# A change to a kernel

A Trainium2 kernel in raw Bass. Each change is traced through the code before it is run; then its result is given, and at the end why.

## The inputs

From the reference program:

~~~python
D_MODEL = 1024
BATCH = 1
SEQ = 2048
DEPTH = 1
DEC_BATCH = 8
DEC_SEQ = 16
PAST_LEN = 512
CHUNK = 64
HEAD_DIM = 64
N_FOX_HEADS = 8
FOX_WIDTH = N_FOX_HEADS * HEAD_DIM
SSM_CH_PER_GROUP = 16
SSM_GROUPS = 16
SSM_WIDTH = SSM_GROUPS * SSM_CH_PER_GROUP
SSM_STATE = 64
N_MEM_HEADS = 4
MEM_WIDTH = N_MEM_HEADS * HEAD_DIM
N_MEM = 256
MIX_WIDTH = FOX_WIDTH + SSM_WIDTH + MEM_WIDTH
Q_BLOCK = 128
EPS = 1e-6
IN_SIZES = (FOX_WIDTH, FOX_WIDTH, FOX_WIDTH, FOX_WIDTH, N_FOX_HEADS, SSM_WIDTH, SSM_WIDTH, MEM_WIDTH, MEM_WIDTH)
IN_COLS = 4 * FOX_WIDTH + N_FOX_HEADS + 2 * SSM_WIDTH + 2 * MEM_WIDTH
kernel_name = "hybrid_fox_s5_memory_stream_step"
~~~

The reference program's inputs, by name, type and shape:

~~~text
x_prompt: float32 [1, 2048, 1024]
x_sample: float32 [8, 16, 1024]
mem_prompt: float32 [1, 256, 1024]
cache_fox_k: float32 [1, 8, 512, 8, 64]
cache_fox_v: float32 [1, 8, 512, 8, 64]
cache_fox_logf: float32 [1, 8, 512, 8]
state_ssm_re: float32 [1, 8, 16, 64]
state_ssm_im: float32 [1, 8, 16, 64]
cache_mem_k: float32 [1, 8, 256, 4, 64]
cache_mem_v: float32 [1, 8, 256, 4, 64]
norm_g: float32 [1, 1024]
w_in: float32 [1, 1024, 3080]
b_forget: float32 [1, 8]
fox_q_norm: float32 [1, 64]
fox_k_norm: float32 [1, 64]
ssm_a_re: float32 [1, 16, 64]
ssm_a_im: float32 [1, 16, 64]
ssm_log_dt: float32 [1, 16]
ssm_b_re: float32 [1, 16, 64, 16]
ssm_b_im: float32 [1, 16, 64, 16]
ssm_c_re: float32 [1, 16, 16, 64]
ssm_c_im: float32 [1, 16, 16, 64]
ssm_d: float32 [1, 16, 16]
w_glu: float32 [1, 256, 256]
b_glu: float32 [1, 256]
mem_norm: float32 [1, 1024]
w_mem_kv: float32 [1, 1024, 512]
mem_q_norm: float32 [1, 64]
mem_k_norm: float32 [1, 64]
w_out: float32 [1, 1024, 1024]
~~~

## The kernel

This version passes the check below. Parts that the changes do not touch are left out, as marked.

~~~python
from contextlib import ExitStack
import numpy as np
import concourse.bass as bass
from concourse import mybir
P = 128
D_MODEL = 1024
KC = D_MODEL // P
SEQ = 2048
DEC_BATCH = 8
DEC_SEQ = 16
TOKENS = SEQ + DEC_BATCH * DEC_SEQ
TILES = TOKENS // P
PROMPT_TILES = SEQ // P
PAST = 512
HD = 64
FOX_HEADS = 8
FOX = FOX_HEADS * HD
GROUPS = 16
CH = 16
SSM = GROUPS * CH
STATE = 64
MEM_HEADS = 4
MEM = MEM_HEADS * HD
N_MEM = 256
# ... lines 25 to 38 left out
AX = mybir.AxisListType
class Place:
    def __init__(self, nc, stack, prefix):
        self.nc, self.stack, self.prefix, self.sems = nc, stack, prefix, []
        stack.callback(self.clear)
# ... lines 44 to 47 left out
    def sb(self, name, shape, dt=F32):
        return self.stack.enter_context(self.nc.sbuf_tensor(f"{self.prefix}_{name}", shape, dt))
    def ps(self, name, shape, dt=F32):
        return self.stack.enter_context(self.nc.psum_tensor(f"{self.prefix}_{name}", shape, dt))
    def sem(self, name):
        self.sems.append(self.nc.alloc_semaphore(name=f"{self.prefix}_{name}"))
        return self.sems[-1]
def fl(ap):
    return ap.bitcast(F32)
# ... lines 57 to 64 left out
MEM_TILE = TILES
PARTS = ((0, 3), (3, 6), (6, 8))
class Room:
    def __init__(self, ap):
        self.ap, self.at = ap, 0
# ... lines 70 to 81 left out
        tiles = [PROMPT_TILES] + list(range(PROMPT_TILES)) if p != "memkv" else [MEM_TILE, MEM_TILE + 1]
# ... lines 83 to 88 left out
def projection_order(items, visits, behind, beside):
    order = [("weights_in", 0), ("x", 0), ("weights", 0, 0), ("weights", 0, 1), ("weights", 0, 2)]
    behind = list(behind)
    n_of = [sum(1 for w in visits[:v] if w[0] == p) for v, (p, _, _) in enumerate(visits)]
    def slot(v):
        if behind and v >= behind[0][0]:
            order.extend(behind.pop(0)[1])
    for v, (p, t, j) in enumerate(visits):
        first = v == 0 or visits[v - 1][0] != p
        last = v + 1 == len(visits) or visits[v + 1][0] != p
        for part in range(3):
# ... lines 100 to 120 left out
    for _, steps in behind:
        order.extend(steps)
    return order
class Slots:
    def __init__(self):
        self.steps = {}
# ... lines 127 to 146 left out
    at = 0
# ... lines 148 to 225 left out
def sample_steps(s, start):
# ... lines 227 to 232 left out
    for b in range(DEC_BATCH):
        at = start + 6 + PERIOD * b
# ... lines 235 to 245 left out
        s.put(at + 11, "smp_probs_read", b)
        s.put(at + 11, "smp_turn_rest", b)
        s.put(at + 12, "smp_rest_read", b)
        s.put(at + 13, "smp_values", b)
# ... lines 250 to 256 stand in the diff
    pass_start = {p: next(v for v, x in enumerate(visits) if x[0] == p) for p in PASSES}
    prep, main = state_steps()
    behind = [(3, s) for s in prep]
    behind += [(pass_start["keys"] + (1 if n < 5 else 2), s) for n, s in enumerate(main)]
# ... lines 261 to 269 left out
    order = projection_order(items, visits, behind, beside)
    def upto(v, passes, each=1):
        return sum(each if isinstance(each, int) else each[p] for p, _, _ in visits[:max(v + 1, 0)] if p in passes)
# ... lines 273 to 301 left out
    NX = sum(1 for p, _, _ in items if p == "state")
    def turned_loads(j):
        return sum(1 for i in range(NX, j + 1) if i % 3 == j % 3)
    def natural(v):
        p, t, _ = visits[v]
# ... lines 307 to 324 left out
        return sum(len(natural_of[w]) for w in range(v + 1) if w % 2 == b)
    def turned_stored_upto(v, b):
        return sum(1 for w in range(v + 1) if w % 2 == b and visits[w][0] in HEADS)
    L = 16
    PAIRS = GROUPS // 2
    NB = SEQ // L
# ... lines 331 to 337 left out
    RE, IM = 0, 1
# ... lines 339 to 343 left out
    KT = PAST // P
    HP, MP = FOX_HEADS // 2, MEM_HEADS // 2
    MROWS = MEM_HEADS * T
    KEYS = PAST + T
    with ExitStack() as stack:
# ... lines 349 to 355 stand in the diff
        xs = a.sb("xs", [P, 3, 2, KC, P], F32R)
        x_turned = a.sb("x_turned", [P, 2, D_MODEL])
        turned = x_turned[:, :, :].rearrange("p u (h t) -> p u h t", t=P)
        work = a.sb("work", [P, D_MODEL])
        sq, qn = work[:, 0:FOX], work[:, FOX:2 * FOX]
        parts = a.sb("parts", [P, 2, FOX_HEADS, 2 * HD])
# ... lines 362 to 367 left out
        bias = a.sb("bias", [P, FOX_HEADS])
# ... lines 369 to 373 left out
        s_const, s_norm, s_gain = a.sem("const"), a.sem("norm"), a.sem("gains")
# ... lines 375 to 383 left out
        s_tr, s_tev = a.sem("turned"), a.sem("turned_read")
# ... lines 385 to 387 left out
        r.at = 17152 + 4352
# ... lines 389 to 397 left out
        scan, before = r.take(2, PAIRS, NBS, at=scan_at), r.take(2, PAIRS, NBS, at=scan_at + 2 * PAIRS * NBS)
# ... lines 399 to 402 left out
        dt, decay, theta, turns, ang, ang2, mag, cos, sin, den, rden, am1, zr, zi, x1, x2 = (
# ... lines 404 to 436 left out
        kc, vc, mk, mv = r.take(KT, FOX), r.take(KT, FOX), r.take(N_MEM // P, MEM), r.take(N_MEM // P, MEM)
# ... lines 438 to 440 left out
        top, negmax, dens, rdens, mneg, mden, mrden = (r.take(2) for _ in range(7))
        probs, mprobs = r.take(KEYS), r.take(N_MEM, rows=MROWS)
        pt, ptn, mpt = r.take(KT, P), r.take(P), r.take(2, MROWS)
# ... lines 444 to 446 left out
        t_ps, s_ps, n_ps = b_ps[0:2], b_ps[2], tr_ps[1][:, :, :].rearrange("p c t -> p (c t)")
# ... lines 448 to 461 left out
        def _(sp):
            for what, *n in order:
# ... lines 464 to 484 left out
                if what == "parameters":
                    with nc.allow_non_contiguous_dma(reason="parameters: a thousand words each"):
# ... lines 487 to 497 left out
                        if n[0] == 2:
                            for k, c in enumerate((I["ssm_c_re"], I["ssm_c_im"])):
                                for twice in range(2):
                                    sp.dma_start(craw[:, k, :, twice, :],
                                                 c[0].rearrange("(i g) p n -> (g p) i n", i=2)).then_inc(s_load, 16)
                        if n[0] == 3:
                            sp.dma_start(skip.rearrange("q g p -> q (g p)"),
                                         I["ssm_d"][0].rearrange("g p -> (g p)").partition_broadcast(CH)).then_inc(s_load, 16)
                            for k, h in enumerate((I["state_ssm_re"], I["state_ssm_im"])):
                                sp.dma_start(hraw[:, k, :], h[0].rearrange("b (g r) n -> (b g) (r n)", r=2)).then_inc(s_load, 16)
                if what == "early_in":
# ... lines 509 to 515 stand in the diff
                    qa, ka, qb, kb = (fl(x[:, :]) for x in K.first_head)
                    dst, src = ((qa[:, :], D.q[0, :, 0:SEQ]), (ka[0:HD, :], D.k[0, 0:HD, 0:SEQ]),
                                (ka[HD:P, :], D.k[0, 0:HD, 0:SEQ]), (qb[0:HD, :], D.q[0, 0:HD, 0:SEQ]),
                                (kb[0:HD, :], D.k[0, HD:P, 0:SEQ]), (kb[ROW_C:ROW_C + 2, :], D.decay[:, 0, :]))[k]
# ... lines 520 to 529 left out
                if what == "turned_in" and n[0] >= NX:
# ... lines 531 to 536 left out
                    first = next(i for i in range(NX) if items[i][1] == t)
# ... lines 538 to 549 left out
                if what == "turn" and visits[n[0]][0] in HEADS:
                    v = n[0]
                    p, t, _ = visits[v]
# ... lines 553 to 664 left out
        def _(pe):
# ... lines 666 to 1455 left out
        def _(pool):
            G = nc.gpsimd
# ... lines 1458 to 1468 left out
            for what, *n in order:
# ... lines 1470 to 1478 left out
                if what == "first" and visits[n[0]][0] in HEADS:
                    v = n[0]
                    p, t, _ = visits[v]
# ... lines 1482 to 1490 left out
                if what == "s5_toep_zero":
                    pool.wait_ge(s_sg, 16)
                    G.memset(toep, 0.0).then_inc(s_zeroed, 1)
                if what == "decay_in":
                    s5_done(pool)
                    G.memset(tri, -1.0).then_inc(s_ones, 1)
                    G.memset(ones, -1.0).then_inc(s_ones, 1)
                    G.memset(sones, 1.0).then_inc(s_ones, 1)
                    pool.wait_ge(s_ones, 3)
                    G.affine_select(out=tri, in_=tri, compare_op=ALU.is_ge, fill=0.0,
                                    base=0, pattern=[[1, P]], channel_multiplier=-1).then_inc(s_ones, 2)
                if what == "early_fill":
# ... lines 1503 to 1513 stand in the diff
                    for x in (vn, dec, qblk, mqblk, ptn):
                        G.memset(x, 0.0).then_inc(s_zero, 1)
                    G.memset(sel, 0.0).then_inc(s_zero, 1)
                    G.memset(rep[:, :, :], 0.0).then_inc(s_zero, 1)
                    pool.wait_ge(s_zero, 7)
                    G.affine_select(out=sel, in_=sel, compare_op=ALU.not_equal, fill=1.0, base=0,
# ... lines 1520 to 1647 stand in the diff
            load(fl(qb[h][0:HD, :]), D.q[head, 0:HD, 0:SEQ])
            load(fl(kb[h][0:HD, :]), D.k[head, HD:P, 0:SEQ])
            load(fl(kb[h][ROW_C:ROW_C + 2, :]), D.decay[:, head, :])
        def load_values(sp, head):
            h, i = head % 2, head // 2
# ... lines 1653 to 1677 stand in the diff
                sp.dma_start(K.w_raw[:, c, :], w_out[c * P:(c + 1) * P, :]).then_inc(K.s_w[c], 16)
            for h in range(FOX_HEADS):
                sp.dma_start(D.fox[SEQ:, h * HD:(h + 1) * HD].rearrange("(b t) d -> b t d", t=DEC_SEQ),
                             D.wide[:, h * DEC_SEQ:(h + 1) * DEC_SEQ, h * HD:(h + 1) * HD]).then_inc(s_gather, 16)
            for h in range(MEM_HEADS):
                sp.dma_start(D.mem[SEQ:, h * HD:(h + 1) * HD].rearrange("(b t) d -> b t d", t=DEC_SEQ),
# ... lines 1684 to 1688 left out
            for head in range(FOX_HEADS - 2, FOX_HEADS):
                store(sp, head)
            sp.wait_ge(s_gather, 16 * (FOX_HEADS + MEM_HEADS))
            for c in range(KC):
                sp.wait_ge(K.s_w[c], 16)
            for h in range(2):
# ... lines 1695 to 1862 stand in the diff
        a = Place(nc, stack, "out")
        w_hi, w_lo = a.sb("w_hi", [P, KC, D_MODEL], F32R), a.sb("w_lo", [P, KC, D_MODEL], F32R)
        s_wh, s_wl = a.sem("w_hi"), a.sem("w_lo")
        x, ssm = a.sb("x", [P, 2, D_MODEL]), a.sb("ssm", [P, 2, KS, P])
        fox, mem = a.sb("fox", [P, 2, 2, FOX]), a.sb("mem", [P, 2, 2, MEM])
# ... lines 1868 to 1872 left out
        s_in, s_store = ([a.sem(f"{k}{i}") for i in range(2)] for k in ("in", "stored"))
# ... lines 1874 to 1876 left out
        LOADS = 5
        block = stack.enter_context(nc.Block())
        PARTS = ((0, 4), (6, 8), (4, 6))
        def tiles(eng, body):
# ... lines 1881 to 1887 left out
        def rows(array, sample, t):
# ... lines 1889 to 1892 left out
        def _(sp):
# ... lines 1894 to 1923 left out
        def _(pool):
# ... lines 1925 to 1931 left out
        def _(pe):
            pe.sem_inc(s_xt, 4)
            def turn(t, u):
# ... lines 1935 to 1957 left out
        def _(act):
            def split(t, u):
# ... lines 1960 to 1976 left out
        def _(dve):
            def split(t, u):
# ... lines 1979 to 2000 left out
    K, D = Names(), Names()
# ... lines 2002 to 2005 left out
        D.q, D.k = scratch("q", (FOX_HEADS, P, TOKENS)), scratch("k", (FOX_HEADS, P, TOKENS))
        D.mq, D.mk = scratch("mq", (MEM_HEADS, P, TOKENS)), scratch("mk", (MEM_HEADS, P, N_MEM))
        D.q_s, D.mq_s = scratch("q_s", (P, FOX)), scratch("mq_s", (P, MEM))
        D.decay, D.decay_s = scratch("decay", (2, FOX_HEADS, SEQ)), scratch("decay_s", (DEC_BATCH, FOX_HEADS, PAST + DEC_SEQ))
        D.fox_gate, D.mem_gate = scratch("fox_gate", (TOKENS, FOX)), scratch("mem_gate", (TOKENS, MEM))
        D.fox, D.mem = scratch("fox", (TOKENS, FOX)), scratch("mem", (TOKENS, MEM))
        D.wide, D.mwide = scratch("wide", (DEC_BATCH, P, FOX)), scratch("mwide", (DEC_BATCH, MEM_HEADS * DEC_SEQ, MEM))
        D.ssm = scratch("ssm", (SSM, TOKENS))
        D.xt, D.sg = scratch("xt", (TILES + 2, P, 2, KC, P)), scratch("sg", (P, 2, 8, TOKENS // 8))
        D.ssm_in, D.ssm_out = scratch("ssm_in", (8, SSM, TOKENS // 8)), scratch("ssm_out", (8, SSM, TOKENS // 8))
        x, xs = I["x_prompt"].rearrange("b s d -> (b s) d"), I["x_sample"].rearrange("b s d -> (b s) d")
        D.x, D.xs = x, xs
        D.y = O["y_prompt"].rearrange("b s d -> (b s) d")
        D.ys = O["y_sample"].rearrange("b s d -> (b s) d")
        D.cache_k = I["cache_fox_k"][0].rearrange("b t h d -> b t (h d)")
        D.cache_v = I["cache_fox_v"][0].rearrange("b t h d -> b t (h d)")
        D.cache_mk = I["cache_mem_k"][0].rearrange("b t h d -> b t (h d)")
        D.cache_mv = I["cache_mem_v"][0].rearrange("b t h d -> b t (h d)")
        D.cache_logf = I["cache_fox_logf"][0]
        D.o_k = O["fox_k_prompt"].rearrange("l b t h d -> (l b t) (h d)")
        D.o_v = O["fox_v_prompt"].rearrange("l b t h d -> (l b t) (h d)")
        D.o_k_s = O["fox_k_sample"].rearrange("l b t h d -> (l b t) (h d)")
        D.o_v_s = O["fox_v_sample"].rearrange("l b t h d -> (l b t) (h d)")
        D.o_logf = O["fox_logf_prompt"].rearrange("l b t h -> (l b t) h")
        D.o_logf_s = O["fox_logf_sample"].rearrange("l b t h -> (l b t) h")
        D.o_mk = O["mem_k_prompt"].rearrange("l b t h d -> (l b t) (h d)")
        D.o_mv = O["mem_v_prompt"].rearrange("l b t h d -> (l b t) (h d)")
        mem = I["mem_prompt"].rearrange("b s d -> (b s) d")
# ... lines 2034 to 2037 left out
        D.rows_of = rows_of
        K.ident, K.identb, K.causal = a.sb("ident", [P, P]), a.sb("identb", [P, P], BF16), a.sb("causal", [P, P], BF16)
        K.neghalf, K.one = a.sb("neghalf", [P, FOX_HEADS]), a.sb("one", [P, 1])
        K.logits = a.sb("logits", [P, TILES * FOX_HEADS])
        K.place = a
        K.s_early, K.s_early_fill = a.sem("early"), a.sem("early_fill")
# ... lines 2044 to 2074 left out
~~~

## The check

Each version is built for the chip and then run in the instruction-level simulator with its race detector on. The run must end, and the outputs must be finite and agree with the reference within bounds. A version can fail by a data race, a semaphore race, a deadlock, NaN or inf, wrong values, a read of memory that it has not written, or a refusal by the build. The simulator fills memory that was never written with NaN and refuses most reads of bytes that still belong to an earlier tile.

## Change 1, to the kernel above

~~~diff
--- before.py
+++ after.py
@@ -250,7 +250,7 @@
         s.put(at + 14, "smp_out", b)
         s.put(at + 15, "smp_values_in", b + 1)
         s.put(at + 15, "smp_store", b)
-ROW_C, ROW_MAX = HD, 96
+ROW_C = HD
 def before_attention(nc, K, D, I, O):
     items, visits = projection_visits()
     NV = len(visits)
@@ -349,7 +349,7 @@
         a = Place(nc, stack, "in")
         with ExitStack() as mixer:
             s5_room = Place(nc, mixer, "s5").sb("room", [P, ROOM])
-        K.first_head = [K.place.sb(k, [n, SEQ], F32R) for k, n in (("qa", P), ("ka", P), ("qb", ROW_MAX + 1), ("kb", ROW_MAX + 1))]
+        K.first_head = [K.place.sb(k, [n, SEQ], F32R) for k, n in (("qa", P), ("ka", P), ("qb", ROW_C + 2), ("kb", ROW_C + 2))]
         late_room = a.sb("late", [P, ROOM - 4 * SEQ])
         wh, wl = a.sb("wh", [P, KC, WIDE], F32R), a.sb("wl", [P, KC, WIDE], F32R)
         raw = a.sb("raw", [P, KC, WIDE])
@@ -509,7 +509,7 @@
                     k = n[0]
                     if k == 0:
                         s5_done(sp)
-                        sp.wait_ge(K.s_early_fill, 4)
+                        sp.wait_ge(K.s_early_fill, 1)
                         for b in range(2):
                             sp.wait_ge(s_tout[b], 16 * turned_stored_upto(pass_start["memkv"] - 1, b))
                         sp.wait_ge(s_decay, 16 * 2)
@@ -1503,11 +1503,7 @@
                     s5_done(pool)
                     pool.wait_ge(s_hr, heads_upto(NV - 1))
                     pool.wait_ge(s_sel, 4)
-                    _, _, qb, kb = (fl(x[:, :]) for x in K.first_head)
-                    G.memset(kb[ROW_C:ROW_MAX, :], 0.0).then_inc(K.s_early_fill, 1)
-                    G.memset(kb[ROW_MAX:ROW_MAX + 1, :], 1.0).then_inc(K.s_early_fill, 1)
-                    G.memset(qb[ROW_C:ROW_MAX, :], 0.0).then_inc(K.s_early_fill, 1)
-                    pool.wait_ge(K.s_early_fill, 3)
+                    qb = fl(K.first_head[2][:, :])
                     G.memset(qb[ROW_C:ROW_C + 2, :], 1.0).then_inc(K.s_early_fill, 1)
                 if what == "smp_fill":
                     s5_done(pool)
@@ -1520,128 +1516,139 @@
                                     pattern=[[-1, FOX_HEADS], [0, T]], channel_multiplier=1).then_inc(s_sel, 2)
                     G.affine_select(out=rep[:, :, :], in_=rep[:, :, :], compare_op=ALU.not_equal, fill=1.0, base=0,
                                     pattern=[[0, FOX_HEADS], [-1, T]], channel_multiplier=1).then_inc(s_sel, 2)
-class Block512:
-    def __init__(self, head, kind, b, out):
-        self.head, self.h, self.kind, self.b, self.out = head, head % 2, kind, b, out
-        fox = kind == "fox"
-        self.key_blocks = 4 * (b + 1) if fox else N_MEM // P
-        self.groups = []
-        for r in range(4):
-            keys = (4 * b + r + 1) * P if fox else N_MEM
-            self.groups += [(r, k0, min(512, keys - k0)) for k0 in range(0, keys, 512)]
-        self.tops = len(self.groups) // 4
-    def first_query(self, k):
-        return max(0, k - 4 * self.b) * P if self.kind == "fox" else 0
-    def diagonal(self, k):
-        return self.kind == "fox" and k >= 4 * self.b
-LEAD = 4
-LAG = 1
-def attention_schedule(blocks, per_head):
-    steps = [(s, k) for s, b in enumerate(blocks) for k in range(b.key_blocks)]
-    start = [steps.index((s, 0)) for s in range(len(blocks))]
-    todo = [(s, n) for s, b in enumerate(blocks) for n in range(len(b.groups))]
-    width = [blocks[s].groups[n][2] for s, n in todo]
-    total = [sum(len(b.groups) for b in blocks[:s + 1]) for s in range(len(blocks))]
-    order, done, rows = [], 0, 0
-    def maximum():
-        nonlocal done
-        s, n = todo[done]
-        order.append(("max", s, n))
-        done += 1
-    def turn_rows():
-        nonlocal rows
-        while rows < len(blocks) and total[rows] <= done:
-            order.append(("row", rows))
-            rows += 1
-    def value(v):
-        order.append(("value",) + steps[v])
-        if v + 1 == len(steps) or steps[v + 1][1] == 0:
-            order.append(("copy", steps[v][0]))
-        if v and steps[v][1] == 0:
-            order.append(("turn", steps[v][0] - 1))
-    while done < total[0]:
-        maximum()
-    turn_rows()
-    for g in range(2):
-        order.append(("keys",) + steps[g])
-    order += [("low",) + steps[0], ("split", 0)]
-    debt = 0
-    for g in range(len(steps)):
-        debt += max((sum(width[done:total[s]]) - debt) / (max(start[s] - LEAD, g) - g + 1)
-                    for s in range(len(blocks))) if done < len(todo) else 0
-        ready = rows < len(blocks) and total[rows] <= done
-        if ready and g + 2 < len(steps) and steps[g + 2][0] == rows and steps[g + 2][1] == 0:
-            turn_rows()
-            ready = False
-        if g + 2 < len(steps):
-            order.append(("keys",) + steps[g + 2])
-        if g + 2 + LEAD in start[per_head::per_head]:
-            order.append(("split", start.index(g + 2 + LEAD)))
-        if ready:
-            turn_rows()
-        must = max([total[s] for s in range(len(blocks)) if start[s] - LEAD <= g], default=0)
-        while done < len(todo) and (done < must or debt >= width[done]):
-            debt = max(0, debt - width[done])
-            maximum()
-        if g - LAG >= 2 and steps[g - LAG - 1][1] == 0:
-            order.append(("norm", steps[g - LAG - 2][0]))
-        if g + 1 < len(steps):
-            order.append(("low",) + steps[g + 1])
-        if g >= LAG:
-            value(g - LAG)
-    for v in range(len(steps) - LAG, len(steps)):
-        value(v)
-    last = len(blocks) - 1
-    return order + [("turn", last), ("norm", last)]
+class Tile:
+    def __init__(self, kind, t):
+        self.kind, self.t = kind, t
+        self.blocks = t + 1 if kind == "fox" else N_MEM // P
+        self.banks = -(-self.blocks // 4)
+        self.lane = t % 2
+class Round:
+    def __init__(self, head, tiles, group):
+        self.head, self.tiles, self.group = head, tiles, group
+        self.banks = []
+        for x in tiles:
+            if x.kind == "fox":
+                self.banks += [[(x, k, min(4, x.blocks - k), 0)] for k in range(0, x.blocks, 4)]
+        mem = [x for x in tiles if x.kind == "mem"]
+        if mem:
+            self.banks.append([(x, 0, x.blocks, x.blocks * i) for i, x in enumerate(mem)])
+        self.blocks = [(x, k0 + j, i, at + j) for i, bank in enumerate(self.banks)
+                       for x, k0, n, at in bank for j in range(n)]
+        self.turns = [self.blocks[i:i + 4] for i in range(0, len(self.blocks), 4)]
+GROUPS_OF_ROUNDS = (
+    (((12,), ()), ((13,), ())), (((14,), ()), ((15,), ())),
+    (((8,), (0, 1)), ((9,), (2, 3))), (((10,), (4, 5)), ((11,), (6, 7))),
+    (((4, 5), ()), ((6, 7), ())), (((0, 1, 2, 3), ()),))
+def attention_rounds():
+    rounds, groups = [], []
+    for head in range(FOX_HEADS):
+        for group in GROUPS_OF_ROUNDS:
+            mine = [Round(head, [Tile("fox", t) for t in fox] + [Tile("mem", t) for t in mem], len(groups))
+                    for fox, mem in group]
+            slot = 0
+            for r in mine:
+                r.slot0 = slot
+                slot += len(r.blocks)
+            groups.append(mine)
+            rounds += mine
+    return rounds, groups
+def attention_order(rounds):
+    last = {n: r.group for n, r in enumerate(rounds) if n + 1 == len(rounds) or rounds[n + 1].group != r.group}
+    order = []
+    def some(what, n, at):
+        if 0 <= n < len(rounds):
+            have = len(rounds[n].turns if what == "turn" else rounds[n].banks)
+            order.extend((what, n, i) for i in at if i < have)
+    for n in range(len(rounds) + 5):
+        some("scores", n, (0,))
+        some("exp", n - 1, (2, 3))
+        some("turn", n - 2, (2, 3))
+        if n - 4 in last:
+            order.append(("back", last[n - 4]))
+        if n - 3 in last:
+            order.append(("values", last[n - 3]))
+        some("scores", n, (1, 2))
+        some("turn", n - 1, (0,))
+        some("scores", n, (3,))
+        some("turn", n - 1, (1,))
+        some("exp", n, (0, 1))
+    return order
 def prompt_attention(nc, K, D, w_out):
     NPAIR = FOX_HEADS // 2
     MQ = SEQ // 2
-    PB = 8
-    PER_HEAD = 6
-    blocks = [Block512(head, kind, b, out) for head in range(FOX_HEADS) for kind, b, out in
-              (("fox", 0, 0), ("fox", 1, 1), ("mem", 0, 4), ("fox", 2, 2), ("mem", 1, 5), ("fox", 3, 3))]
-    order = attention_schedule(blocks, PER_HEAD)
-    BLOCKS = len(blocks)
-    numbers = {e: m for m, e in enumerate(e for e in order if e[0] in ("max", "row"))}
-    step0 = [sum(b.key_blocks for b in blocks[:s]) for s in range(BLOCKS + 1)]
+    RING = 5
+    TURNS = 2
+    LANE = HD + 2
+    rounds, groups = attention_rounds()
+    order = attention_order(rounds)
+    SLOTS = max(sum(len(r.blocks) for r in g) for g in groups)
+    bank0, turn0 = ([sum(len(x(r)) for r in rounds[:n]) for n in range(len(rounds) + 1)]
+                    for x in (lambda r: r.banks, lambda r: r.turns))
+    first_round = [next(n for n, r in enumerate(rounds) if r.head == h) for h in range(FOX_HEADS)] + [len(rounds)]
+    first_group = [rounds[n].group for n in first_round[:-1]] + [len(groups)]
+    group_end = [max(n for n, r in enumerate(rounds) if r.group == d) + 1 for d in range(len(groups))]
+    ready, parts_ready = {}, {}
+    count = partial = 0
+    for n, r in enumerate(rounds):
+        for i, bank in enumerate(r.banks):
+            x, k0, blocks, _ = bank[0]
+            if x.banks > 1:
+                partial += 1
+            if k0 + blocks == x.blocks:
+                count += 1
+            parts_ready[n, i] = partial
+            for j in range(i + 1):
+                if r.banks[j][0][0] is x:
+                    ready[n, j] = count
+    def pairs(d):
+        found = []
+        for r in groups[d]:
+            for s, (x, k, _, _) in enumerate(r.blocks):
+                at = (x.kind, x.t // 2)
+                if at not in [f[0] for f in found]:
+                    found.append((at, {}))
+                dict(found)[at][x.lane, k] = r.slot0 + s
+        return found
+    pairs_of = [pairs(d) for d in range(len(groups))]
+    NP = max(len(p) for p in pairs_of)
+    def pair_at(d, x):
+        return [p[0] for p in pairs_of[d]].index((x.kind, x.t // 2))
     with ExitStack() as stack:
         a = Place(nc, stack, "attn")
         qa, ka, qb, kb = ([x, a.sb(f"{k}1", list(x.shape), F32R)] for k, x in zip(("qa", "ka", "qb", "kb"), K.first_head))
-        v = [a.sb(f"v{h}", [P, PROMPT_TILES, HD + 1]) for h in range(2)]
+        v = [a.sb(f"v{h}", [P, PROMPT_TILES, HD]) for h in range(2)]
         mqa = [a.sb(f"mqa{h}", [P, MQ], F32R) for h in range(2)]
-        mqb = [a.sb(f"mqb{h}", [HD + 1, MQ], F32R) for h in range(2)]
+        mqb = [a.sb(f"mqb{h}", [LANE, MQ], F32R) for h in range(2)]
         mka = [a.sb(f"mka{h}", [P, N_MEM], F32R) for h in range(2)]
-        mkb = [a.sb(f"mkb{h}", [HD + 1, N_MEM], F32R) for h in range(2)]
-        mv = [a.sb(f"mv{h}", [P, N_MEM // P, HD + 1]) for h in range(2)]
-        vh, vl = ([a.sb(f"{k}{h}", [P, PROMPT_TILES, HD + 1], F32R) for h in range(2)] for k in ("vh", "vl"))
-        mvh, mvl = ([a.sb(f"{k}{h}", [P, N_MEM // P, HD + 1], F32R) for h in range(2)] for k in ("mvh", "mvl"))
-        probs = a.sb("probs", [P, PB, 512])
-        probs_h, probs_l = (a.sb(k, [P, PB, 512], F32R) for k in ("probs_h", "probs_l"))
-        tops, negmax = a.sb("tops", [P, 2, 16]), a.sb("negmax", [P, 2, 4])
-        rden = a.sb("rden", [P, 2, 4])
-        out = a.sb("out", [P, 2, PER_HEAD, 4, HD])
-        turned = a.sb("turned", [HD + 1, 512])
-        m_ps = [a.ps(f"sm{i}", [P, 512]) for i in range(2)]
-        k_ps = [a.ps(f"sk{i}", [P, 512]) for i in range(3)]
-        v_ps = [a.ps(f"pv{i}", [HD + 1, 512]) for i in range(2)]
-        o_ps = a.ps("o", [P, 4, HD + 1])
+        mkb = [a.sb(f"mkb{h}", [LANE, N_MEM], F32R) for h in range(2)]
+        mv = [a.sb(f"mv{h}", [P, N_MEM // P, HD]) for h in range(2)]
+        probs = a.sb("probs", [P, 2, 4, 4, P])
+        pt = a.sb("probs_turned", [P, 2, SLOTS, P])
+        tops, negmax = a.sb("tops", [P, 2, 4]), a.sb("negmax", [P, 2, 4])
+        dens, den, rden = a.sb("dens", [P, 3, NP, 2, 4]), a.sb("den", [P, 3, NP, 2]), a.sb("rden", [P, 3, NP, 2])
+        out = a.sb("out", [P, 2, PROMPT_TILES + MQ // P, HD])
+        turned = a.sb("turned", [P, NP, P])
+        s_ps = [a.ps(f"s{i}", [P, 4, P]) for i in range(RING)]
+        t_ps = [a.ps(f"t{i}", [P, 4, P]) for i in range(TURNS)]
+        v_ps = a.ps("pv", [P, NP, P])
         s_fill, s_load = [a.sem(f"fill{h}") for h in range(2)], [a.sem(f"load{h}") for h in range(2)]
-        s_zero = a.sem("zero")
-        s_max, s_top, s_negmax = a.sem("maxscores"), a.sem("top"), a.sem("negmax")
-        s_keys, s_exp, s_value, s_rden, s_norm = (a.sem(k) for k in ("keyscores", "exp", "value", "rden", "norm"))
-        s_vh, s_vl, s_low = a.sem("values_hi"), a.sem("values_lo"), a.sem("low")
-        s_copy, s_back = a.sem("out_copied"), a.sem("out_turned")
+        s_score, s_top, s_neg, s_exp = (a.sem(k) for k in ("scores", "top", "negmax", "exp"))
+        s_turn, s_read_a, s_read_v = (a.sem(k) for k in ("turned", "turned_read_a", "turned_read_v"))
+        s_value, s_copy, s_back, s_den, s_rden, s_norm = (a.sem(k) for k in (
+            "values", "out_copied", "out_turned", "den", "rden", "norm"))
         s_store = [a.sem(f"stored{h}") for h in range(2)]
         s_vload = [a.sem(f"values_loaded{h}") for h in range(2)]
-        LOADS, VLOADS, STORES, FILLS = 6, 7, 2, (3, 6)
+        LOADS, VLOADS, STORES, FILLS = 6, 7, 2, (2, 3)
         s_gather = a.sem("gather")
         block = stack.enter_context(nc.Block())
+        def read_upto(q):
+            return (q + 1) // 2, q // 2
         def load_queries_keys(sp, head):
             h = head % 2
             def load(dst, src):
                 sp.dma_start(dst, src).then_inc(s_load[h], 16)
             if head >= 2:
-                sp.wait_ge(s_keys, step0[(head - 1) * PER_HEAD])
+                sp.wait_ge(s_score, bank0[first_round[head - 1]])
             load(fl(qa[h][:, :]), D.q[head, :, 0:SEQ])
             load(fl(ka[h][0:HD, :]), D.k[head, 0:HD, 0:SEQ])
             load(fl(ka[h][HD:P, :]), D.k[head, 0:HD, 0:SEQ])
@@ -1653,25 +1660,24 @@
             def vload(dst, src):
                 sp.dma_start(dst, src).then_inc(s_vload[h], 16)
             if head >= 2:
-                sp.wait_ge(s_value, step0[(head - 1) * PER_HEAD])
-            vload(v[h][:, :, 0:HD], D.o_v[:, head * HD:(head + 1) * HD].rearrange("(k p) d -> p k d", p=P))
+                sp.wait_ge(s_value, first_group[head - 1])
+            vload(v[h][:, :, :], D.o_v[:, head * HD:(head + 1) * HD].rearrange("(k p) d -> p k d", p=P))
             vload(fl(mqa[h][:, :]), D.mq[i, :, h * MQ:(h + 1) * MQ])
             vload(fl(mqb[h][0:HD, :]), D.mq[i, 0:HD, h * MQ:(h + 1) * MQ])
             vload(fl(mka[h][0:HD, :]), D.mk[i, 0:HD, :])
             vload(fl(mka[h][HD:P, :]), D.mk[i, 0:HD, :])
             vload(fl(mkb[h][0:HD, :]), D.mk[i, HD:P, :])
-            vload(mv[h][:, :, 0:HD], D.o_mv[:, i * HD:(i + 1) * HD].rearrange("(k p) d -> p k d", p=P))
+            vload(mv[h][:, :, :], D.o_mv[:, i * HD:(i + 1) * HD].rearrange("(k p) d -> p k d", p=P))
         def store(sp, head):
             h, i = head % 2, head // 2
-            sp.wait_ge(s_norm, (head + 1) * PER_HEAD)
+            sp.wait_ge(s_norm, first_group[head + 1])
             sp.dma_start(D.fox[0:SEQ, head * HD:(head + 1) * HD].rearrange("(t p) d -> p t d", p=P),
-                         out[:, h, 0:4, :, :].rearrange("p b t d -> p (b t) d")).then_inc(s_store[h], 16)
+                         out[:, h, 0:PROMPT_TILES, :]).then_inc(s_store[h], 16)
             sp.dma_start(D.mem[h * MQ:(h + 1) * MQ, i * HD:(i + 1) * HD].rearrange("(t p) d -> p t d", p=P),
-                         out[:, h, 4:6, :, :].rearrange("p b t d -> p (b t) d")).then_inc(s_store[h], 16)
+                         out[:, h, PROMPT_TILES:, :]).then_inc(s_store[h], 16)
         @block.sync
         def _(sp):
             load_values(sp, 0)
-            sp.wait_ge(s_fill[1], FILLS[1])
             load_queries_keys(sp, 1)
             load_values(sp, 1)
             for c in range(KC):
@@ -1695,168 +1701,161 @@
                 sp.wait_ge(s_store[h], 16 * STORES * NPAIR)
         @block.tensor
         def _(pe):
-            for what, s, *n in order:
-                b = blocks[s]
-                fox, h = b.kind == "fox", b.h
-                q0 = b.b * 512
-                if what == "max":
-                    r, k0, width = b.groups[n[0]]
-                    m = numbers[what, s, n[0]]
-                    bank, q = m_ps[m % 2], slice(q0 + r * P, q0 + (r + 1) * P)
-                    if n[0] == 0 and s == 0:
+            X = nc.tensor
+            for what, s, *rest in order:
+                if what == "scores":
+                    r, i = rounds[s], rest[0]
+                    h, g = r.head % 2, bank0[s] + i
+                    if i == 0 and s == 0:
                         pe.wait_ge(K.s_early, 16 * LOADS)
-                        for k in range(2):
-                            pe.wait_ge(s_fill[k], FILLS[k])
-                    if n[0] == 0 and s % PER_HEAD == 0 and s:
-                        pe.wait_ge(s_load[h], (b.head + 1) // 2 * (16 * LOADS))
-                    if n[0] == 0 and s % PER_HEAD == 2:
-                        pe.wait_ge(s_vload[h], (b.head // 2 + 1) * (16 * VLOADS))
-                    if m >= 2:
-                        pe.wait_ge(s_top, m - 1)
-                    if fox:
-                        nc.tensor.matmul(bank[:, 0:width], qa[h][:, q], ka[h][:, k0:k0 + width], start=True, stop=False)
-                        if k0 + width == q.stop:
-                            nc.tensor.matmul(bank[:, width - P:width], K.identb[:, :], K.causal[:, :],
-                                             start=False, stop=False)
-                        nc.tensor.matmul(bank[:, 0:width], qb[h][0:ROW_C + 2, q], kb[h][0:ROW_C + 2, k0:k0 + width],
-                                         start=False, stop=True).then_inc(s_max, 1)
-                    else:
-                        nc.tensor.matmul(bank[:, 0:width], mqa[h][:, q], mka[h][:, 0:width], start=True, stop=False)
-                        nc.tensor.matmul(bank[:, 0:width], mqb[h][0:HD, q], mkb[h][0:HD, 0:width],
-                                         start=False, stop=True).then_inc(s_max, 1)
-                if what == "row":
-                    m = numbers[what, s]
-                    pe.wait_ge(s_negmax, s + 1)
-                    pe.wait_ge(s_top, m - 1)
-                    for r in range(4):
-                        last = nc.tensor.transpose(m_ps[m % 2][0:1, r * P:(r + 1) * P], negmax[:, s % 2, r:r + 1],
-                                                   K.ident[:, :])
-                    last.then_inc(s_max, 1)
-                if what == "keys":
-                    k, g = n[0], step0[s] + n[0]
-                    at = b.first_query(k)
-                    bank, keys, q = k_ps[g % 3], slice(k * P, (k + 1) * P), slice(q0 + at, q0 + 512)
-                    if k == 0:
-                        pe.wait_ge(s_top, numbers["row", s] + 1)
-                    if g >= 3:
-                        pe.wait_ge(s_exp, 2 * (g - 2))
-                    if fox:
-                        nc.tensor.matmul(bank[:, at:512], ka[h][:, keys], qa[h][:, q], start=True, stop=False)
-                        if b.diagonal(k):
-                            nc.tensor.matmul(bank[:, at:at + P], K.causal[:, :], K.identb[:, :], start=False, stop=False)
-                        nc.tensor.matmul(bank[:, at:512], kb[h][:, keys], qb[h][:, q],
-                                         start=False, stop=True).then_inc(s_keys, 1)
-                    else:
-                        nc.tensor.matmul(bank[:, :], mka[h][:, keys], mqa[h][:, q], start=True, stop=False)
-                        nc.tensor.matmul(bank[:, :], mkb[h][:, keys], mqb[h][:, q],
-                                         start=False, stop=True).then_inc(s_keys, 1)
-                if what == "value":
-                    k, g = n[0], step0[s] + n[0]
-                    pe.wait_ge(s_low, g + 1)
-                    if k == 0 and s % PER_HEAD == 0:
-                        pe.wait_ge(s_vl, 2 * (b.head + 1))
-                    if k == 0 and s >= 2:
-                        pe.wait_ge(s_copy, s - 1)
-                    at = b.first_query(k)
-                    hi_v, lo_v = (vh[h], vl[h]) if fox else (mvh[h], mvl[h])
-                    for j, (vals, part) in enumerate(((hi_v, probs_h), (hi_v, probs_l), (lo_v, probs_h))):
-                        last = nc.tensor.matmul(v_ps[s % 2][:, at:512], vals[:, k, :], part[:, g % PB, at:512],
-                                                start=(k == 0 and j == 0), stop=(k == b.key_blocks - 1 and j == 2))
+                    if i == 0 and s == first_round[r.head] and s:
+                        pe.wait_ge(s_fill[h], FILLS[h])
+                        pe.wait_ge(s_load[h], (r.head + 1) // 2 * (16 * LOADS))
+                    if r.banks[i][0][0].kind == "mem":
+                        pe.wait_ge(s_fill[h], FILLS[h])
+                        pe.wait_ge(s_vload[h], (r.head // 2 + 1) * (16 * VLOADS))
+                    if g >= RING:
+                        pe.wait_ge(s_exp, g - RING + 1)
+                    for x, k0, n, at in r.banks[i]:
+                        bank, q, keys = s_ps[g % RING], slice(x.t * P, (x.t + 1) * P), slice(k0 * P, (k0 + n) * P)
+                        if x.kind == "fox":
+                            X.matmul(bank[:, at:at + n, :], qa[h][:, q], ka[h][:, keys], start=True, stop=False)
+                            if k0 + n == x.blocks:
+                                X.matmul(bank[:, at + n - 1, :], K.identb[:, :], K.causal[:, :], start=False, stop=False)
+                            last = X.matmul(bank[:, at:at + n, :], qb[h][:, q], kb[h][:, keys], start=False, stop=True)
+                        else:
+                            X.matmul(bank[:, at:at + n, :], mqa[h][:, q], mka[h][:, keys], start=True, stop=False)
+                            last = X.matmul(bank[:, at:at + n, :], mqb[h][:, q], mkb[h][:, keys], start=False, stop=True)
+                    last.then_inc(s_score, 1)
+                if what == "turn":
+                    r, q = rounds[s], turn0[s] + rest[0]
+                    mine = r.turns[rest[0]]
+                    pe.wait_ge(s_exp, bank0[s] + max(i for _, _, i, _ in mine) + 1)
+                    if q >= TURNS:
+                        pe.wait_ge(s_read_v if q % 2 else s_read_a, q // 2)
+                    for j, (_, _, i, at) in enumerate(mine):
+                        last = X.transpose(t_ps[q % TURNS][:, j, :], probs[:, s % 2, i, at, :], K.ident[:, :])
+                    last.then_inc(s_turn, 1)
+                if what == "values":
+                    h = groups[s][0].head % 2
+                    by_a, by_v = read_upto(turn0[group_end[s]])
+                    pe.wait_ge(s_read_a, by_a)
+                    pe.wait_ge(s_read_v, by_v)
+                    pe.wait_ge(s_vload[h], (groups[s][0].head // 2 + 1) * (16 * VLOADS))
+                    if s:
+                        pe.wait_ge(s_norm, s)
+                    for j, ((kind, _), slots) in enumerate(pairs_of[s]):
+                        vals = v[h] if kind == "fox" else mv[h]
+                        for k in range(max(k for _, k in slots) + 1):
+                            for lane in range(2):
+                                if (lane, k) in slots:
+                                    last = X.matmul(v_ps[lane * HD:(lane + 1) * HD, j, :], vals[:, k, :],
+                                                    pt[:, s % 2, slots[lane, k], :], start=k == 0,
+                                                    stop=(lane, k + 1) not in slots)
                     last.then_inc(s_value, 1)
-                if what == "turn":
+                if what == "back":
                     pe.wait_ge(s_copy, s + 1)
-                    if s >= 1:
-                        pe.wait_ge(s_norm, s)
-                    for r in range(4):
-                        last = nc.tensor.transpose(o_ps[:, r, :], turned[:, r * P:(r + 1) * P], K.ident[0:HD + 1, 0:HD + 1])
+                    for j in range(len(pairs_of[s])):
+                        last = X.transpose(v_ps[:, j, :], turned[:, j, :], K.ident[:, :])
                     last.then_inc(s_back, 1)
         @block.scalar
         def _(act):
-            for what, s, *n in order:
-                if what == "copy":
-                    act.wait_ge(s_value, step0[s] + blocks[s].key_blocks)
-                    if s >= 1:
+            F = nc.scalar.activation
+            for what, s, *rest in order:
+                if what == "exp":
+                    r, i = rounds[s], rest[0]
+                    g, d = bank0[s] + i, r.group
+                    act.wait_ge(s_neg, ready[s, i])
+                    if s >= 2:
+                        act.wait_ge(s_turn, turn0[s - 1])
+                    if d >= 3:
+                        act.wait_ge(s_norm, d - 2)
+                    for x, k0, n, at in r.banks[i]:
+                        j = pair_at(d, x)
+                        total = den[:, d % 3, j, x.lane:x.lane + 1] if x.banks == 1 else \
+                            dens[:, d % 3, j, x.lane, k0 // 4:k0 // 4 + 1]
+                        top = r.tiles.index(x)
+                        last = F(probs[:, s % 2, i, at:at + n, :], s_ps[g % RING][:, at:at + n, :], ACT.Exp,
+                                 bias=negmax[:, s % 2, top:top + 1], accum_out=total)
+                    last.then_inc(s_exp, 1)
+                if what == "turn" and (turn0[s] + rest[0]) % 2 == 0:
+                    r, q = rounds[s], turn0[s] + rest[0]
+                    n, at = len(r.turns[rest[0]]), r.slot0 + 4 * rest[0]
+                    act.wait_ge(s_turn, q + 1)
+                    if r.group >= 2:
+                        act.wait_ge(s_value, r.group - 1)
+                    F(pt[:, r.group % 2, at:at + n, :], t_ps[q % TURNS][:, 0:n, :], ACT.Copy).then_inc(s_read_a, 1)
+                if what == "values":
+                    act.wait_ge(s_value, s + 1)
+                    if s:
                         act.wait_ge(s_back, s)
-                    nc.scalar.activation(turned[:, :], v_ps[s % 2][:, :], ACT.Copy).then_inc(s_copy, 1)
-                if what == "split":
-                    b = blocks[s]
-                    act.wait_ge(s_vload[b.h], (b.head // 2 + 1) * (16 * VLOADS))
-                    nc.scalar.activation(vh[b.h][:, :, :], v[b.h][:, :, :], ACT.Copy).then_inc(s_vh, 1)
-                    nc.scalar.activation(mvh[b.h][:, :, :], mv[b.h][:, :, :], ACT.Copy).then_inc(s_vh, 1)
-                if what != "keys":
-                    continue
-                g, at = step0[s] + n[0], blocks[s].first_query(n[0])
-                act.wait_ge(s_keys, g + 1)
-                if g >= PB:
-                    act.wait_ge(s_low, g - PB + 1)
-                nc.scalar.activation(probs[:, g % PB, at:512], k_ps[g % 3][:, at:512], ACT.Exp).then_inc(s_exp, 1)
-                if g >= PB:
-                    act.wait_ge(s_value, g - PB + 1)
-                nc.scalar.activation(probs_h[:, g % PB, at:512], k_ps[g % 3][:, at:512], ACT.Exp).then_inc(s_exp, 1)
+                    n = len(pairs_of[s])
+                    F(turned[:, 0:n, :], v_ps[:, 0:n, :], ACT.Copy).then_inc(s_copy, 1)
         @block.gpsimd
         def _(pool):
+            G = nc.gpsimd
+            G.memset(fl(qb[1][ROW_C:ROW_C + 2, :]), 1.0).then_inc(s_fill[1], 1)
             for h in range(2):
-                nc.gpsimd.memset(fl(mkb[h][HD:HD + 1, :]), 1.0).then_inc(s_fill[h], 1)
-            nc.gpsimd.memset(fl(kb[1][ROW_C:ROW_MAX, :]), 0.0).then_inc(s_fill[1], 1)
-            nc.gpsimd.memset(fl(kb[1][ROW_MAX:ROW_MAX + 1, :]), 1.0).then_inc(s_fill[1], 1)
-            for h in range(2):
-                pool.wait_ge(s_fill[h], FILLS[h])
-            for head in range(FOX_HEADS):
-                h = head % 2
-                for j, (x, x_hi, x_lo) in enumerate(((v, vh, vl), (mv, mvh, mvl))):
-                    pool.wait_ge(s_vh, 2 * head + j + 1)
-                    nc.gpsimd.tensor_tensor(x_lo[h][:, :, :], x[h][:, :, :], fl(x_hi[h][:, :, :]),
-                                            ALU.subtract).then_inc(s_vl, 1)
+                G.memset(fl(mqb[h][HD:LANE, :]), 0.0).then_inc(s_fill[h], 1)
+                G.memset(fl(mkb[h][HD:LANE, :]), 0.0).then_inc(s_fill[h], 1)
         @block.vector
         def _(dve):
             V = nc.vector
-            for h in range(2):
-                if h:
-                    V.memset(fl(qb[h][ROW_C:ROW_MAX, :]), 0.0).then_inc(s_zero, 1)
-                    dve.wait_ge(s_zero, 1)
-                    V.memset(fl(qb[h][ROW_C:ROW_C + 2, :]), 1.0).then_inc(s_fill[h], 1)
-                V.memset(v[h][:, :, HD:HD + 1], 1.0).then_inc(s_fill[h], 1)
-                V.memset(mv[h][:, :, HD:HD + 1], 1.0).then_inc(s_fill[h], 1)
-            for what, s, *n in order:
-                b = blocks[s]
-                if what == "max":
-                    r, k0, width = b.groups[n[0]]
-                    m = numbers[what, s, n[0]]
-                    top = tops[:, s % 2, n[0]:n[0] + 1]
-                    if n[0] == 0 and s >= 2:
-                        dve.wait_ge(s_negmax, s - 1)
-                    dve.wait_ge(s_max, m + 1)
-                    V.tensor_reduce(top, m_ps[m % 2][:, 0:width], AX.X, ALU.max).then_inc(s_top, 1)
-                    if n[0] == len(b.groups) - 1:
-                        dve.wait_ge(s_top, m + 1)
-                        if s >= 2:
-                            dve.wait_ge(s_max, numbers["row", s - 2] + 1)
-                        V.tensor_reduce(negmax[:, s % 2, :],
-                                        tops[:, s % 2, 0:4 * b.tops].rearrange("p (r n) -> p r n", n=b.tops),
-                                        AX.X, ALU.max, negate=True).then_inc(s_negmax, 1)
-                if what == "low":
-                    g, at = step0[s] + n[0], b.first_query(n[0])
-                    dve.wait_ge(s_exp, 2 * g + 2)
-                    if g >= PB:
-                        dve.wait_ge(s_value, g - PB + 1)
-                    V.tensor_tensor(probs_l[:, g % PB, at:512], probs[:, g % PB, at:512],
-                                    fl(probs_h[:, g % PB, at:512]), ALU.subtract).then_inc(s_low, 1)
-                if what == "row":
-                    m = numbers[what, s]
-                    dve.wait_ge(s_max, m + 1)
-                    q = slice(b.b * 512, (b.b + 1) * 512)
-                    row = qb[b.h][ROW_MAX:ROW_MAX + 1, q] if b.kind == "fox" else mqb[b.h][HD:HD + 1, q]
-                    V.tensor_copy(row, m_ps[m % 2][0:1, :]).then_inc(s_top, 1)
-                if what == "norm":
+            for what, s, *rest in order:
+                if what == "scores":
+                    r, i = rounds[s], rest[0]
+                    g = bank0[s] + i
+                    x, k0, n, _ = r.banks[i][0]
+                    top = r.tiles.index(x)
+                    bank = s_ps[g % RING]
+                    dve.wait_ge(s_score, g + 1)
+                    if s >= 2:
+                        dve.wait_ge(s_exp, bank0[s - 1])
+                    if x.kind == "mem":
+                        V.tensor_reduce(negmax[:, s % 2, top:top + 2], bank[:, :, :].rearrange("p (x n) k -> p x (n k)", x=2),
+                                        AX.X, ALU.max, negate=True).then_inc(s_neg, 1)
+                    elif x.banks == 1:
+                        V.tensor_reduce(negmax[:, s % 2, top:top + 1], bank[:, 0:n, :].rearrange("p n k -> p (n k)"),
+                                        AX.X, ALU.max, negate=True).then_inc(s_neg, 1)
+                    else:
+                        first = i - k0 // 4
+                        V.tensor_reduce(tops[:, s % 2, i:i + 1], bank[:, 0:n, :].rearrange("p n k -> p (n k)"),
+                                        AX.X, ALU.max).then_inc(s_top, 1)
+                        if k0 + n == x.blocks:
+                            dve.wait_ge(s_top, parts_ready[s, i])
+                            V.tensor_reduce(negmax[:, s % 2, top:top + 1], tops[:, s % 2, first:i + 1],
+                                            AX.X, ALU.max, negate=True).then_inc(s_neg, 1)
+                if what == "turn" and (turn0[s] + rest[0]) % 2 == 1:
+                    r, q = rounds[s], turn0[s] + rest[0]
+                    n, at = len(r.turns[rest[0]]), r.slot0 + 4 * rest[0]
+                    dve.wait_ge(s_turn, q + 1)
+                    if r.group >= 2:
+                        dve.wait_ge(s_value, r.group - 1)
+                    V.tensor_copy(pt[:, r.group % 2, at:at + n, :], t_ps[q % TURNS][:, 0:n, :]).then_inc(s_read_v, 1)
+                if what == "back":
+                    head = groups[s][0].head
+                    h, u, tiles = head % 2, s % 3, [x for r in groups[s] for x in r.tiles]
+                    fox = [x for x in tiles if x.kind == "fox"]
+                    mem = [x for x in tiles if x.kind == "mem"]
+                    nf = len(fox) // 2
+                    dve.wait_ge(s_exp, bank0[group_end[s]])
+                    if fox[0].banks > 1:
+                        V.tensor_reduce(den[:, u, 0:nf, :], dens[:, u, 0:nf, :, 0:fox[0].banks], AX.X, ALU.add)\
+                            .then_inc(s_den, 1)
+                        dve.wait_ge(s_den, sum(1 for g in groups[:s + 1] if g[0].tiles[0].banks > 1))
+                    n = len(tiles) // 2
+                    V.reciprocal(rden[:, u, 0:n, :], den[:, u, 0:n, :]).then_inc(s_rden, 1)
+                    dve.wait_ge(s_rden, s + 1)
                     dve.wait_ge(s_back, s + 1)
-                    if s >= 2:
-                        dve.wait_ge(s_norm, s - 1)
-                    V.reciprocal(rden[:, s % 2, :], o_ps[:, :, HD]).then_inc(s_rden, 1)
-                    dve.wait_ge(s_rden, s + 1)
-                    if s % PER_HEAD == 0 and b.head >= 2:
-                        dve.wait_ge(s_store[b.h], (b.head // 2) * (16 * STORES))
-                    V.tensor_tensor(out[:, b.h, b.out, :, :], o_ps[:, :, 0:HD],
-                                    rden[:, s % 2, :, None].to_broadcast([P, 4, HD]), ALU.mult).then_inc(s_norm, 1)
+                    if s == first_group[head] and head >= 2:
+                        dve.wait_ge(s_store[h], (head // 2) * (16 * STORES))
+                    spans = [(0, nf, fox[0].t)] + ([(nf, n, PROMPT_TILES + mem[0].t)] if mem else [])
+                    for j0, j1, at in spans:
+                        w = 2 * (j1 - j0)
+                        last = V.tensor_tensor(
+                            out[:, h, at:at + w, :], v_ps[:, j0:j1, :].rearrange("p j (l d) -> p (j l) d", l=2),
+                            rden[:, u, j0:j1, :].rearrange("p j l -> p (j l)")[:, :, None].to_broadcast([P, w, HD]), ALU.mult)
+                    last.then_inc(s_norm, 1)
 def output_phase(nc, K, D):
     KF, KS = FOX // P, SSM // P
     with ExitStack() as stack:
~~~

### Trace

1. The hunks, in order.
 - `ROW_MAX` goes and `ROW_C = HD` stays.
 - `K.first_head` qb and kb shrink from 97 to 66 partitions.
 - sp waits `K.s_early_fill` >= 1 instead of 4.
 - `early_fill` keeps one memset, on qb rows 64:66.
 - `Block512` and `attention_schedule` become `Tile`, `Round`, `attention_rounds` and `attention_order`.
 - `prompt_attention` gets new buffers: probs [P,2,4,4,P], `pt`, dens/den/rden, five `s_ps`, two `t_ps` and one `v_ps`. `FILLS` becomes (2,3).
 - Load, store, PE, ACT, Pool and DVE bodies are rewritten.

2. Early fill. Is any byte of qb or kb of head 0 unwritten? The early DMAs write qb[0:64], kb[0:64] and kb[64:66]; the memset writes qb[64:66]. Together they cover all 66 rows. The one increment meets the wait of 1, and the DMAs come after it on sp. PE's `K.s_early, 16 * LOADS` therefore covers the memset too. Whether an omitted line also waits on `s_early_fill` cannot be seen.

3. Rows of the other operands. Pool writes qb[1][64:66], then rows 64:66 of mqb and mkb for each h. `s_fill[0]` reaches 2 and `s_fill[1]` reaches 3, equal to `FILLS`. kb[1][64:66] comes from the decay load. The dropped sp wait on `s_fill[1]` guarded a memset of kb[1] that no longer exists; the remaining memsets are disjoint from the loads. PE waits `s_fill` at head 1's start and before mem scores. Covered.

4. Space. In PSUM, `[P,4,P]` is one 2 KiB bank, so 5 + 2 banks. The largest group has pairs fox 4, mem 0 and mem 1, so NP = 3 and `v_ps` is 1536 bytes, one bank. The total is eight. In SBUF, SLOTS = 31 (15+16, also 11+4+12+4), so `pt` takes 31744 bytes and probs 16384, against 49152 for three old probs buffers. vh and vl vanish and `out` stays at 12288. SBUF use falls.

5. Shapes of rounds. Tile 12 has 13 blocks in banks 4,4,4,1. (8 | 0,1) has 4,4,1 plus a mem bank of 4. (4,5) has 4,1,4,2, and (0,1,2,3) has 1,2,3,4. Every round has four banks, so indices 0 to 3 of `tops` and probs fit. The turn counts are 4,4,3,3 respectively, and `some` skips missing indices. For tile 5 at i=3, `first` = 3 - 1 = 2, so `tops[2:4]` is reduced. The mem bank has `top` = 1 and writes `negmax[1:3]`. Correct.

6. Score banks. Does the second mem tile's `start=True` spoil the first? The Trainium skill on PSUM says `first_mm` clears bits, not data. The first tile's pair of matmuls has ended, so its numbers stay. In a fox bank, start, causal addition (only on the tile's last block, in the bank that holds it) and qb/kb follow in order, all within the columns that start covers.

7. Score ring. g=5 waits `s_exp` >= 1, the exp of g=0 in the same bank. Can this lock? scores(n,3), g = 4n+3, needs `s_exp` >= 4n-1, that is exp(n-1,2), which the order places after scores(n,0). scores(n,1) needs exp(n-1,0), placed at the end of iteration n-1. exp(n,0) needs all four scores of n, placed before it. No cycle. DVE reads a bank before ACT, since exp waits `s_neg` of the complete tile, so DVE and ACT do not meet in a bank.

8. `ready` and `s_neg`. Tile 12 raises `count` once, at i=3, and `ready[0,0..3]` becomes 1. Round (4,5) raises it at i=1 and i=3. DVE increments `s_neg` exactly at those places, and once for a mem bank. `parts_ready` counts multi-bank reductions the same way as `s_top`. Matches.

9. Turns. q=2 waits `s_read_a` >= 1 (turn 0 read); q=3 waits `s_read_v` >= 1 (turn 1 read). Even turns are read by ACT only, odd by DVE only. In round (0,1,2,3), turn 0 takes blocks from banks 0, 1 and 2, and `max(i)+1` = 3 exps are awaited. Turn indices come in increasing order: (n-1,0) and (n-1,1) in iteration n, the rest at n+1. Evacuation writes slot0+4*idx and `pairs` assigns slot0+s, the same numbers.

10. `pt` reuse. Group d waits `s_value` >= d-1, values of d-2. The tight case is a one-round group d-1: values(d-2) falls in iteration first(d)+1 and precedes turn(first(d),0) in that iteration. Probs reuse waits `s_turn` >= turn0[s-1], whose last turn is emitted early in iteration s, before exp(s,0). No cycle.

11. `v_ps`. Values(s) waits `s_norm` >= s, copy waits `s_value`, back waits `s_copy`, norm waits `s_back`. back(d-1) falls at last(d-1)+4 and values(d) at last(d)+3, the same iteration at the earliest, with back emitted first. Lanes 0 and 1 interleave their accumulation in one bank: do their starts clear each other? They write partitions 0:64 and 64:128, different quadrants, which the Trainium skill calls independent. Successive pairs j share quadrants, but pair j has ended. Output partitions 0 and 64 are permitted column positions.

12. Denominators. Within each group all fox tiles have equal bank counts (4; 4; 3; 3; 2; 1), so `0:fox[0].banks` reads only written cells. Mem and one-bank totals go straight to `den`. Reuse modulo 3 waits `s_norm` >= d-2; back(d-3) is at the latest in iteration first(d), before exp(first(d),0). rden's earlier reader is ordered through `s_exp`. `s_den` is awaited with the count of multi-bank groups up to s, and `s_rden` with s+1.

13. Output. After the back transposes a row holds (lane, d), so "p (j l) d" gives consecutive tiles: fox 8 and 9 go to out[8:10], mem 0 to 3 to out[16:20]. All 24 tiles are written before `store` waits 6*(head+1). Each norm has one PSUM input and one SBUF input, legal on VectorE. Two norms can share one increment on the last: VectorE's queue is FIFO.

14. Reloads. `s_score >= bank0[first_round[head-1]]` covers the q/k readers of head-2. `s_value >= first_group[head-1]` covers v, and mem scores too, as PE matmuls complete in program order. Load counts 6 and 7 match; PE waits 96 and 112 per use. The loop joining loads and stores is in omitted lines.

15. Values. Scores are [query, key], the maximum is per query, the bias is per partition, and decay rides on rows 64:66. Values use fp32 `pt` and fp32 `v`, at least as accurate as the split. The causal term uses the identb/causal orientation that the old maximum used.

16. No fault appears in the printed lines. The riskiest new access is the shared `v_ps`, which `pe.wait_ge(s_norm, s)` and the order of back before values close. What remains open is builder acceptance of 3-D outputs against 2-D moving operands. The forecast is a pass.

Verdict before the run: it passes the check (chance of passing: 83 in 100).

### Result

The version passed the check. It also gave the right result on a Trainium2 chip.

## Why change 1 passed

A near version deadlocked:

~~~text
DeadlockException: Deadlock detected!
simulate(): machine quiescent with 15 timeline(s) still parked — deadlock:
  Core 0: PE waits for ACT, ACT waits for DVE, DVE waits for PE.
  The program has branches, so an instruction said to be still to come may never run.
  Core 0: PE is stuck at I-11324 (Matmult, kernel.py:1722): attn_exp (Sem117) is 44 and must be >= 45. ACT I-15724 (Activation, kernel.py:1778) would add 1, but ACT is stuck at it; 307 more instructions would add to it.
[cut]
~~~

From that version to this one:

~~~diff
--- before.py
+++ after.py
@@ -1626,5 +1626,5 @@
         pt = a.sb("probs_turned", [P, 2, SLOTS, P])
         tops, negmax = a.sb("tops", [P, 2, 4]), a.sb("negmax", [P, 2, 4])
-        dens, den, rden = a.sb("dens", [P, 2, NP, 2, 4]), a.sb("den", [P, 2, NP, 2]), a.sb("rden", [P, 2, NP, 2])
+        dens, den, rden = a.sb("dens", [P, 3, NP, 2, 4]), a.sb("den", [P, 3, NP, 2]), a.sb("rden", [P, 3, NP, 2])
         out = a.sb("out", [P, 2, PROMPT_TILES + MQ // P, HD])
         turned = a.sb("turned", [P, NP, P])
@@ -1769,10 +1769,10 @@
                     if s >= 2:
                         act.wait_ge(s_turn, turn0[s - 1])
-                    if d >= 2:
-                        act.wait_ge(s_norm, d - 1)
+                    if d >= 3:
+                        act.wait_ge(s_norm, d - 2)
                     for x, k0, n, at in r.banks[i]:
                         j = pair_at(d, x)
-                        total = den[:, d % 2, j, x.lane:x.lane + 1] if x.banks == 1 else \
-                            dens[:, d % 2, j, x.lane, k0 // 4:k0 // 4 + 1]
+                        total = den[:, d % 3, j, x.lane:x.lane + 1] if x.banks == 1 else \
+                            dens[:, d % 3, j, x.lane, k0 // 4:k0 // 4 + 1]
                         top = r.tiles.index(x)
                         last = F(probs[:, s % 2, i, at:at + n, :], s_ps[g % RING][:, at:at + n, :], ACT.Exp,
@@ -1835,5 +1835,5 @@
                 if what == "back":
                     head = groups[s][0].head
-                    h, u, tiles = head % 2, s % 2, [x for r in groups[s] for x in r.tiles]
+                    h, u, tiles = head % 2, s % 3, [x for r in groups[s] for x in r.tiles]
                     fox = [x for x in tiles if x.kind == "fox"]
                     mem = [x for x in tiles if x.kind == "mem"]
~~~

The easiest place to break was the reuse of `den`/`dens`, because `exp` waits on a later stage. `act.wait_ge(s_norm, d - 2)` with three slots keeps it right. Rule, from the code: on each engine's in-order stream, the awaited `back` must be reachable before the waiting `exp` is done.

`back` of a group stands in iteration last+4. The two groups before d span at least three rounds (2+1), so `back` of d-3 falls no later than iteration first(d), ahead of `exp(first(d), 0)`.

The near version kept two slots and waited `s_norm` >= d-1. Head 0 uses rounds 0 to 10; group 5 has one round, and group 6 starts at round 11. `exp(11, 0)` needed five norms, including group 4's. Group 4 ends at round 9, so its `back` stands in iteration 13. In iteration 12, PE reaches `scores(12, 1)`, bank 49, and waits for 49-5+1 = 45 exps. Rounds 0 to 10 supply 44, exactly the message's values. ACT waits for DVE's norm; DVE likely waits at PE's next score. Now group 6 needs four norms; group 3's `back` stands in iteration 11, before that `exp`.

The trace in hindsight. The forecast was right. Step 12 decided it: "back(d-3) is at the latest in iteration first(d), before exp(first(d),0)" recounts correctly, tight at group 6 (7+4 = 11). Step 7 overstates one need: `exp(n, 0)` awaits all four scores of n only where a single tile fills the round, since `ready` of (4,5) or (0,1,2,3) is met earlier; its conclusion of no cycle stands. Step 16 names `v_ps` as riskiest, while the near run shows the `den` wait deadlocks with one slot fewer; step 12 had already closed it. Step 14 leaves the loop joining loads and stores to omitted lines, and step 2 an unseen `s_early_fill` waiter. The pass settles, for the simulator, those two and the doubt about 3-D outputs against 2-D operands; the separate chip run gave the right result.

To carry over. When a software-pipelined schedule makes an early stage wait for a late stage to free a buffer, count iterations from the awaited stage to the waiter using the shortest groups, and check that every engine can reach the awaited stage without the waiter's own increment.
